# Retimed modulation-unit loads in the closing stages, and the PE clock-keeping matmuls moved from the layer boundaries to the end of the start phase

A Trainium2 kernel in raw Bass, reviewed for correctness before it was run.

## The reference

~~~python
import jax, jax.numpy as jnp
from jax import lax
import numpy as np
D_MODEL = 2048
BATCH = 1
SEQ = 256
DEPTH = 2
CTX_LEN = 256
GRID_W = 64
HEAD_DIM = 128
N_HEADS = (D_MODEL // 2) // HEAD_DIM
N_KV_HEADS = N_HEADS // 4
GQA_GROUP = N_HEADS // N_KV_HEADS
Q_WIDTH = N_HEADS * HEAD_DIM
KV_WIDTH = N_KV_HEADS * HEAD_DIM
N_FOURIER_GROUPS = 4
FOURIER_WIDTH = D_MODEL // 2
FOURIER_GROUP_DIM = FOURIER_WIDTH // N_FOURIER_GROUPS
EVEN_IN_WIDTH = FOURIER_WIDTH + Q_WIDTH + 2 * KV_WIDTH
EVEN_MIX_WIDTH = FOURIER_WIDTH + Q_WIDTH
WINDOW = 128
BLOCK = 128
ATTN_SCALE = HEAD_DIM ** -0.5
ROPE_THETA = 10000.0
ROPE_AXIS_DIM = HEAD_DIM // 2
CONV_WIDTH = 3
CONV_DIM = D_MODEL
D_FF = 4 * D_MODEL
N_MOD = 6
NORM_EPS = 1e-6
NEG_INF = -1e30
kernel_name = "hybrid_fourier_swa_shortconv_dit"
def rmsnorm(t, gain):
    tf = t.astype(jnp.float32)
    tf = tf * lax.rsqrt(jnp.mean(tf * tf, axis=-1, keepdims=True) + NORM_EPS)
    return tf.astype(t.dtype) * gain
def modulate(t, gain, shift, scale):
    return rmsnorm(t, gain) * (1 + scale) + shift
def axial_rope_tables(n_tok):
    rows = n_tok // GRID_W
    row = jnp.repeat(jnp.arange(rows, dtype=jnp.float32), GRID_W)
    col = jnp.tile(jnp.arange(GRID_W, dtype=jnp.float32), rows)
    inv_freq = ROPE_THETA ** (-jnp.arange(0, ROPE_AXIS_DIM, 2, dtype=jnp.float32) / ROPE_AXIS_DIM)
    ang = jnp.stack([row[:, None] * inv_freq, col[:, None] * inv_freq], axis=1)
    return jnp.cos(ang), jnp.sin(ang)
def apply_axial_rope(t, cos, sin):
    b, n, h, _ = t.shape
    tf = t.astype(jnp.float32).reshape(b, n, h, 2, 2, ROPE_AXIS_DIM // 2)
    t1, t2 = tf[..., 0, :], tf[..., 1, :]
    cs, sn = cos[None, :, None], sin[None, :, None]
    out = jnp.stack([t1 * cs - t2 * sn, t2 * cs + t1 * sn], axis=-2)
    return out.reshape(b, n, h, HEAD_DIM).astype(t.dtype)
def to_heads(t, n_heads):
    return t.reshape(t.shape[0], t.shape[1], n_heads, HEAD_DIM)
def fourier_mix(u):
    b, n, _ = u.shape
    ug = u.astype(jnp.float32).reshape(b, n, N_FOURIER_GROUPS, FOURIER_GROUP_DIM)
    y = jnp.fft.fft2(ug, axes=(1, 3)).real * (n * FOURIER_GROUP_DIM) ** -0.5
    return y.reshape(b, n, FOURIER_WIDTH).astype(u.dtype)
def sink_logits(sink):
    return sink.astype(jnp.float32).reshape(N_KV_HEADS, GQA_GROUP, 1, 1)
def sink_softmax(scores, sink_l):
    m = sink_l
    for s in scores:
        m = jnp.maximum(m, s.max(axis=-1, keepdims=True))
    exps = [jnp.exp(s - m) for s in scores]
    den = jnp.exp(sink_l - m)
    for e in exps:
        den = den + e.sum(axis=-1, keepdims=True)
    return [e / den for e in exps]
def band_blocks(t):
    b, n = t.shape[:2]
    tb = t.reshape(b, n // BLOCK, BLOCK, N_KV_HEADS, HEAD_DIM)
    tp = jnp.pad(tb, ((0, 0), (1, 1), (0, 0), (0, 0), (0, 0)))
    return jnp.concatenate([tp[:, :-2], tp[:, 1:-1], tp[:, 2:]], axis=2)
def window_attention(q, k, v, k_ctx, v_ctx, sink):
    b, n = q.shape[:2]
    nb = n // BLOCK
    qb = q.reshape(b, nb, BLOCK, N_KV_HEADS, GQA_GROUP, HEAD_DIM)
    kb, vb = band_blocks(k), band_blocks(v)
    s_loc = jnp.einsum('bnqkgd,bnskd->bnkgqs', qb, kb, preferred_element_type=jnp.float32) * ATTN_SCALE
    s_ctx = jnp.einsum('bnqkgd,bckd->bnkgqc', qb, k_ctx, preferred_element_type=jnp.float32) * ATTN_SCALE
    qi = jnp.arange(BLOCK)[:, None]
    kj = jnp.arange(3 * BLOCK)[None, :]
    kpos = (jnp.arange(nb)[:, None, None] - 1) * BLOCK + kj
    valid = (jnp.abs(kj - BLOCK - qi) <= WINDOW) & (kpos >= 0) & (kpos < n)
    s_loc = jnp.where(valid[None, :, None, None], s_loc, NEG_INF)
    p_loc, p_ctx = sink_softmax([s_loc, s_ctx], sink_logits(sink))
    o = (jnp.einsum('bnkgqs,bnskd->bnqkgd', p_loc.astype(v.dtype), vb)
         + jnp.einsum('bnkgqc,bckd->bnqkgd', p_ctx.astype(v.dtype), v_ctx))
    return o.reshape(b, n, Q_WIDTH)
def context_attention(q_c, k_c, v_c, sink):
    b, m = q_c.shape[:2]
    qg = q_c.reshape(b, m, N_KV_HEADS, GQA_GROUP, HEAD_DIM)
    s = jnp.einsum('bqkgd,bckd->bkgqc', qg, k_c, preferred_element_type=jnp.float32) * ATTN_SCALE
    (p,) = sink_softmax([s], sink_logits(sink))
    o = jnp.einsum('bkgqc,bckd->bqkgd', p.astype(v_c.dtype), v_c)
    return o.reshape(b, m, Q_WIDTH)
def split_even(p):
    return jnp.split(p, [FOURIER_WIDTH, FOURIER_WIDTH + Q_WIDTH, FOURIER_WIDTH + Q_WIDTH + KV_WIDTH], axis=-1)
def short_conv_mix(u, w_in, conv_w, w_out):
    gb, gc, xv = jnp.split(u @ w_in, 3, axis=-1)
    z = gc * xv
    zp = jnp.pad(z, ((0, 0), (1, 1), (0, 0)))
    y = conv_w[0] * zp[:, :-2] + conv_w[1] * zp[:, 1:-1] + conv_w[2] * zp[:, 2:]
    return (gb * y) @ w_out
def sq_relu_mlp(u, w1, w2):
    return jnp.square(jax.nn.relu(u @ w1)) @ w2
def setup_inputs(seed: int = 0) -> dict:
    key = jax.random.key(seed)
    ks = jax.random.split(key, 16)
    n_att = (DEPTH + 1) // 2
    n_conv = DEPTH // 2
    def nrm(k, shape, fan_in):
        return jax.random.normal(k, shape, jnp.float32) * fan_in ** -0.5
    return {
        "x": jax.random.normal(ks[0], (BATCH, SEQ, D_MODEL), jnp.float32),
        "c": jax.random.normal(ks[1], (BATCH, D_MODEL), jnp.float32),
        "ctx": jax.random.normal(ks[2], (BATCH, CTX_LEN, D_MODEL), jnp.float32),
        "c_ctx": jax.random.normal(ks[3], (D_MODEL,), jnp.float32),
        "w_mod": nrm(ks[4], (DEPTH, D_MODEL, N_MOD * D_MODEL), D_MODEL),
        "b_mod": 0.01 * jax.random.normal(ks[5], (DEPTH, N_MOD * D_MODEL), jnp.float32),
        "norm_gains": 1.0 + 0.01 * jax.random.normal(ks[6], (DEPTH, 4, D_MODEL), jnp.float32),
        "att_w_in": nrm(ks[7], (n_att, D_MODEL, EVEN_IN_WIDTH), D_MODEL),
        "att_sink": jax.random.normal(ks[8], (n_att, N_HEADS), jnp.float32),
        "att_w_out": nrm(ks[9], (n_att, EVEN_MIX_WIDTH, D_MODEL), EVEN_MIX_WIDTH),
        "conv_w_in": nrm(ks[10], (n_conv, D_MODEL, 3 * CONV_DIM), D_MODEL),
        "conv_w": nrm(ks[11], (n_conv, CONV_WIDTH, CONV_DIM), CONV_WIDTH),
        "conv_w_out": nrm(ks[12], (n_conv, CONV_DIM, D_MODEL), CONV_DIM),
        "mlp_w1": nrm(ks[13], (DEPTH, D_MODEL, D_FF), D_MODEL),
        "mlp_w2": nrm(ks[14], (DEPTH, D_FF, D_MODEL), D_FF),
    }
def reference(x, c, ctx, c_ctx, w_mod, b_mod, norm_gains, att_w_in, att_sink, att_w_out,
              conv_w_in, conv_w, conv_w_out, mlp_w1, mlp_w2):
    n_tok = x.shape[1]
    cos, sin = axial_rope_tables(n_tok)
    silu_c = jax.nn.silu(c)
    silu_cc = jax.nn.silu(c_ctx)
    h_ctx = ctx
    for l in range(DEPTH):
        g = norm_gains[l]
        is_attn = l % 2 == 0
        ctx_update = any(j % 2 == 0 for j in range(l + 1, DEPTH))
        sh_m, sc_m, gt_m, sh_f, sc_f, gt_f = [t[:, None] for t in
                                              jnp.split(silu_c @ w_mod[l] + b_mod[l], N_MOD, axis=-1)]
        if is_attn or ctx_update:
            csh_m, csc_m, cgt_m, csh_f, csc_f, cgt_f = jnp.split(silu_cc @ w_mod[l] + b_mod[l], N_MOD, axis=-1)
        ux = modulate(x, g[0], sh_m, sc_m)
        if is_attn:
            a = l // 2
            w_in, w_out, sink = att_w_in[a], att_w_out[a], att_sink[a]
            uc = modulate(h_ctx, g[0], csh_m, csc_m)
            if ctx_update:
                f_c, q_c, k_c, v_c = split_even(uc @ w_in)
            else:
                k_c, v_c = jnp.split(uc @ w_in[:, FOURIER_WIDTH + Q_WIDTH:], 2, axis=-1)
            k_c, v_c = to_heads(k_c, N_KV_HEADS), to_heads(v_c, N_KV_HEADS)
            f_x, q_x, k_x, v_x = split_even(ux @ w_in)
            q_x = apply_axial_rope(to_heads(q_x, N_HEADS), cos, sin)
            k_x = apply_axial_rope(to_heads(k_x, N_KV_HEADS), cos, sin)
            v_x = to_heads(v_x, N_KV_HEADS)
            attn_x = window_attention(q_x, k_x, v_x, k_c, v_c, sink)
            mix_x = jnp.concatenate([fourier_mix(f_x), attn_x], axis=-1) @ w_out
            if ctx_update:
                attn_c = context_attention(to_heads(q_c, N_HEADS), k_c, v_c, sink)
                mix_c = jnp.concatenate([fourier_mix(f_c), attn_c], axis=-1) @ w_out
        else:
            m = l // 2
            mix_x = short_conv_mix(ux, conv_w_in[m], conv_w[m], conv_w_out[m])
            if ctx_update:
                mix_c = short_conv_mix(modulate(h_ctx, g[0], csh_m, csc_m), conv_w_in[m], conv_w[m], conv_w_out[m])
        x = x + gt_m * rmsnorm(mix_x, g[1])
        x = x + gt_f * rmsnorm(sq_relu_mlp(modulate(x, g[2], sh_f, sc_f), mlp_w1[l], mlp_w2[l]), g[3])
        if ctx_update:
            h_ctx = h_ctx + cgt_m * rmsnorm(mix_c, g[1])
            h_ctx = h_ctx + cgt_f * rmsnorm(sq_relu_mlp(modulate(h_ctx, g[2], csh_f, csc_f), mlp_w1[l], mlp_w2[l]), g[3])
    return x
_drawn_inputs = setup_inputs
def setup_inputs(seed=0):
    import zlib
    import numpy as np
    out = dict(_drawn_inputs(seed))
    spreads = {}
    factors = {'b_mod': 2.704, 'norm_gains': 3.884, 'att_sink': 8.0}
    for name, (base, spread) in spreads.items():
        noise = np.random.default_rng([zlib.crc32(name.encode()), seed]).standard_normal(out[name].shape)
        drawn = base * np.exp(spread * noise) if base else spread * noise
        out[name] = __import__('jax').numpy.asarray(drawn.astype(out[name].dtype))
    for name, factor in factors.items():
        out[name] = (out[name] * factor).astype(out[name].dtype)
    return out
~~~

## The kernel before

This version passed the check below.

Parts that the change does not touch are left out, as marked.

~~~python
from contextlib import ExitStack
import concourse.bass as bass
from concourse import mybir
F32 = mybir.dt.float32
F32R = mybir.dt.float32r
ALU = mybir.AluOpType
ACT = mybir.ActivationFunctionType
AX_X = mybir.AxisListType.X
RADD = bass.bass_isa.ReduceOp.add
P = 128
D = 2048
T = 256
KC = D // P
GW = 512
SLOTS = 4
CPS = 2
SL = KC // CPS
HEADS, KV_HEADS, HD = 8, 2, 128
GQA = HEADS // KV_HEADS
FG = 4
D_FF = 4 * D
SCALE = float(HD) ** -0.5
EPS_COL, SEL_COL, TAB_FIRST, TAB_W = 256, 258, 260, 2052
HALF = D // 2
UNIT = KC
START_SLABS = 4 * KC
START_F = 3 * KC
EARLY = 8
START_SLOTS = SLOTS + EARLY
PG_Q, PG_KV, PG_F, PG_WO = 0, 2, 3, 5
ATT_COLS = (1024, 1536, 2048, 0, 512)
PG_MLP = (9, 57)
PG_CONV, PG_CO = 41, 53
W_KV, W_F = 2 * SL, 3 * SL
def slab_of(pg):
    return SL * pg
UNITS = [(0, 4, 0), (0, 4, 1), (0, 3, 0), (0, 2, 0), (0, 2, 1), (0, 3, 1), (0, 5, 0),
         (1, 0, 0), (1, 0, 1), (1, 1, 0), (1, 1, 1), (1, 2, 0), (0, 5, 1), (1, 2, 1),
         (1, 3, 0), (1, 3, 1), (1, 4, 0), (1, 4, 1), (1, 5, 0), (1, 5, 1)]
MIX_UNITS = (2, 3)
LATE_UNIT, LATE_SLOTS = 4, 3
DVE_FIRST = 2
POOL_FIRST = 5
COLUMN_UNITS = (5, 17)
GATES = (3, 4, 6, 11, 12, 13, 18, 19)
U_WO, U_MLP0, U_CO, U_MLP1 = 5, 6, 17, 18
PAIRS = KC // 2
UNIT_AT = ((0,), (1,), (), (), (), (2,), (3,), ())
UNIT_EARLY = ((0, ((0,), (1,), (), (2,), (), (3,), (4,), ())), (5, ((0,), (1,), (), (2,), (), (3,), (4,), ())),
              (10, ((0,), (1,), (2,), (), (3,), (4,), (5,), ())), (16, ()))
def sums_before(pg):
    return 2 * pg - 1
def by_tokens(pg):
    return PG_F <= pg < PG_WO + 4 or PG_CO <= pg < PG_CO + 4 or any(
        pg0 <= pg < pg0 + 32 and (pg - pg0) % 8 >= 4 for pg0 in PG_MLP)
def copies_before(pg):
    return 2 * sum(1 for g in range(pg) if g != PG_KV and not by_tokens(g))
def halves_before(pg):
    return pg - (pg > PG_KV)
def pooled_before(un):
    if isinstance(un, int):
        return un - POOL_FIRST - sum(1 for c in COLUMN_UNITS if c < un)
    return un - (POOL_FIRST + 1)
def masks_before(un):
    return pooled_before(un) - sum(1 for g in GATES if POOL_FIRST <= g < un)
def first_slab(un):
    return (un - 3) * UNIT
def unit_col(u):
    l, v, h = UNITS[u]
    return l * 6 * KC + v * KC + h * (KC // 2)
def backbone_program(nc, x_in, c_in, ctx_in, c_ctx, w_mod, b_mod, gains, att_w_in, sink, att_w_out,
                     conv_w_in, conv_w, conv_w_out, mlp_w1, mlp_w2, tables, out):
    with ExitStack() as ctx:
        def sb(name, shape, dt=F32):
            return ctx.enter_context(nc.sbuf_tensor(name, shape, dt))
        def sem(name):
            return ctx.enter_context(nc.semaphore(name))
        x = sb("x", [P, 2, D])
        u = sb("u", [P, KC, 2 * T], F32R)
        with nc.sbuf_tensor("early", [P, EARLY, 1024], F32) as early:
            pass
        h = sb("h", [P, KC, 2 * T], F32R)
        y = sb("y", [P, KC, T])
        fq = sb("fq", [P, KC, T])
        raw = sb("raw", [P, SLOTS, 1024])
        whi = sb("whi", [P, SLOTS, 1024], F32R)
        wlo = sb("wlo", [P, SLOTS, 1024], F32R)
        mraw = sb("mraw", [P, 2, HALF])
        acc = sb("acc", [P, 2, HALF])
        red = sb("red", [P, HALF])
        kv = sb("kv", [P, D])
        tab = sb("tab", [P, TAB_W])
        tmp = [sb(f"tmp{i}", [P, 2, T]) for i in range(2)]
        diag = sb("diag", [P, 4, P])
        st = sb("st", [P, 64])
        junk = sb("junk", [P, GW])
        small = sb("small", [P, 400])
        vt = sb("vt", [P, 12 * KC])
        modc = sb("modc", [P, 2, 2 * KC])
        cs = sb("cs", [P, 2 * KC])
        sg = sb("sg", [P, 2 * KC])
        der = sb("der", [P, KC])
        t8 = sb("t8", [P, KC // 2])
        nsink = sb("nsink", [P, 2, HEADS])
        sinkr = sb("sinkr", [1, HEADS])
        sm = sb("sm", [P, 5, 2 * HEADS])
        ps = ctx.enter_context(nc.psum_tensor("ps", [P, 8, 512], F32))
        ident, ones = tab[:, 0:128], tab[:, 128:256]
        cosT, sinT = tab[:, 260:516], tab[:, 516:772]
        masks = (tab[:, 772:900], tab[:, 900:1028])
        dft = tab[:, 1028:2052].rearrange("p (k n) -> p k n", k=2)
        eps, sel = tab[:, EPS_COL:EPS_COL + 1], tab[:, SEL_COL:SEL_COL + 2]
        crs = junk[:, :].rearrange("p (k m) -> p k m", k=KC)
        cT, gT = small[:, 0:32], small[:, 32:160]
        bT, cwT = small[:, 160:352], small[:, 352:400]
# ... lines 116 to 133 left out
        gate = (kv[:, :], ff[:, 0:D], kv[:, :], ff[:, 0:D])
        bias_row = tab[:, 1028:2052]
        sqj = [ff[:, 2048 + GW * i:2048 + GW * (i + 1)] for i in range(4)]
        mt = [fq[:, 8 + 2 * i:10 + 2 * i, :] for i in range(2)]
# ... lines 138 to 191 left out
        def modc_col(what, which):
            return modc[:, what, :].rearrange("p (c w) -> p c w", w=2)[:, :, which:which + 1]
        def left(slot, half):
            return ps[:, 4 * slot + 2 * half:4 * slot + 2 * half + 2, 0:T]
        def right(slot, half):
            return ps[:, 4 * slot + 2 * half:4 * slot + 2 * half + 2, T:2 * T]
        def two_tiles(bank):
            return ps[:, bank, :].rearrange("p (c t) -> p c t", c=2)
        def row_of(pg, a):
            return ps[:, 4 * (pg % 2) + a, :]
        def turn_bank(slot, b):
            return 4 * slot + (2 + b) % 4
        block = ctx.enter_context(nc.Block())
        @block.sync
        def _(sp):
            def rows(t):
                return t.rearrange("(c p) -> c p", p=P)
            stage = acc[:, 0, :]
            sp.dma_start(tab[:, 0:TAB_FIRST], tables[:, 0:TAB_FIRST]).then_inc(tab_landed, 16)
            sp.dma_start(stage[0:16, 0:128], rows(c_in.rearrange("a d -> (a d)"))).then_inc(small_landed, 16)
            sp.dma_start(stage[16:32, 0:128], rows(c_ctx)).then_inc(small_landed, 16)
# ... lines 213 to 226 left out
            def w_slab(wt, row0, col0, s):
                return wt[bass.ds(row0 + s * CPS * P, CPS * P), bass.ds(col0, GW)].rearrange("(c p) n -> p c n", p=P)
            def load_unit_slab(m, slot, l, k, col0):
                if not (isinstance(m, int) and m < 2):
                    sp.wait_ge(m_used, m - 1)
                sp.dma_start(mraw[:, slot, :], w_mod[l, bass.ds(k * P, P), bass.ds(col0, HALF)]).then_inc(m_landed[slot], 16)
            def group_slabs(wt, row0, col0):
                return lambda s: w_slab(wt, row0, col0, s)
# ... lines 235 to 240 left out
            def stage_loads(w0, wt, row0, col0, un, n_m, l, mcol, ahead, early=False, gate_un=None):
                for i in range(4):
                    source = ahead if i == 3 else out_slab((i + 1) * GW) if wt is None else group_slabs(
                        wt, row0, col0 + (i + 1) * GW)
                    k0, at = UNIT_EARLY[i] if early else (4 * i, UNIT_AT)
                    load_step(w0 + SL * (i + 1), source, first_slab(un) + k0, k0, l, mcol, at if n_m else ())
                    if gate_un is not None and i == 0:
# ... lines 248 to 289 left out
            for w in range(SLOTS, SL):
                att_slab(w)
            sp.dma_start(tab[:, TAB_FIRST:TAB_W], tables[:, TAB_FIRST:TAB_W]).then_inc(tab_landed, 16)
            first_unit_slab(0)
            first_unit_slab(1)
# ... lines 295 to 320 left out
            gate_rows(3)
            stage_loads(slab_of(PG_WO), None, 0, 0, U_WO, 4, 0, mcol(U_WO), group_slabs(mlp_w1[0], 0, 0), True,
                        gate_un=4)
            def mlp_loads(l, u0, loop_units, ahead):
# ... lines 325 to 334 left out
                with sp.Fori(1, 3) as q:
                    quarter(q, q * 2 + u0, loop_units, (1, 1), q * D - HALF, q * D,
                            group_slabs(w1, 0, q * D + D))
                quarter(3, u0 + 6, loop_units, (0, 1), 5 * D + HALF, 2 * D + HALF, ahead, True,
                        (11, 19)[l], (12, None)[l])
            ci, co = conv_w_in[0], conv_w_out[0]
# ... lines 341 to 343 left out
            for t in range(4):
                for j in range(3):
                    wt, col0 = ((ci, 2 * D + t * GW), (ci, t * GW), (ci, D + (t + 1) * GW) if t < 3 else (co, 0))[j]
                    un, k0 = conv_unit(3 * t + j)
                    load_step(slab_of(PG_CONV + 3 * t + j + 1), group_slabs(wt, 0, col0), first_slab(un) + k0, k0, 1,
                              mcol(un))
            stage_loads(slab_of(PG_CO), co, 0, 0, U_CO, 4, 1, mcol(U_CO), group_slabs(mlp_w1[1], 0, 0), True)
            gate_rows(18)
            mlp_loads(1, U_MLP1, 0, None)
            for a in range(2):
                for b in range(4):
                    sp.wait_ge(x_step, 24 + 4 * a + b + 1)
                    sp.dma_start(out[0, a * P:(a + 1) * P, b * 512:(b + 1) * 512],
                                 x[:, a, b * 512:(b + 1) * 512]).then_inc(out_stored, 16)
            sp.wait_ge(out_stored, 16 * 8)
        @block.tensor
        def _(pe):
            stage = acc[:, 0, :]
            pe.wait_ge(tab_landed, 16)
            pe.wait_ge(small_landed, 7 * 16)
            for n, col, dst in ((32, 0, 0), (128, 128, 32), (96, 256, 160), (96, 384, 256), (48, 512, 352)):
                last = pe.transpose(ps[:, 3, dst:dst + n], stage[0:n, col:col + 128], ident[0:n, 0:n])
            last.then_inc(small_t, 1)
            pe.matmul(ps[:, 2, 0:HEADS], ones[0:1, :], sinkr[:, :], start=True, stop=True).then_inc(sink_b, 1)
            def turn_pair(src, d0, b, bank, turned):
                for c in range(2):
                    for a in range(2):
                        k = 2 * b + c
                        last = pe.matmul(ps[:, bank, c * T + a * P:c * T + (a + 1) * P], src[:, a, k * P:(k + 1) * P],
                                         diag[:, d0 + a, :], start=True, stop=True)
                last.then_inc(turned, 1)
            def turn_rows(hv):
                pe.wait_ge(row_copied, hv + 1)
                if hv == 3:
                    pe.wait_ge(modc_step, 1)
                for c in range(8):
                    last = pe.matmul(ps[:, 5 if hv == 2 else 4, hv * 16 + 2 * c:hv * 16 + 2 * c + 2], row[hv % 2][:, c * P:(c + 1) * P],
                                     sel, start=True, stop=True)
                last.then_inc(row_t, 1)
            def beside_slab(w):
                if 0 <= w - PE_TURN_CTX < 8:
                    i = w - PE_TURN_CTX
                    if i == 0:
                        pe.wait_ge(diag_ready, 1)
                    if i >= 2:
                        pe.wait_ge(ctx_copied, i - 1)
                    turn_pair(yt, 2, i, 6 + i % 2, ctx_t)
                if 0 <= w - PE_TURN_X < 8:
                    i = w - PE_TURN_X
                    if i == 0:
                        pe.wait_ge(diag_ready, 2)
                        pe.wait_ge(ctx_copied, 8)
                    if i >= 2:
                        pe.wait_ge(x_copied, i - 1)
                    turn_pair(x, 0, i, 6 + i % 2, x_t)
                if w % KC == PE_TURN_ROWS and w > KC:
                    turn_rows(w // KC - 1)
            def group_slab(pg, slot, src, s):
                for half in range(2):
                    for c in range(CPS):
                        k = s * CPS + c
                        for m in (2 * half, 2 * half + 1):
                            cols = slice(c * GW + m * P, c * GW + (m + 1) * P)
                            bank = ps[:, 4 * slot + m, :]
                            pe.matmul(bank, whi[:, s % SLOTS, cols], src[:, k, :], start=(k == 0), stop=False)
                            last = pe.matmul(bank[:, 0:T], wlo[:, s % SLOTS, cols], src[:, k, 0:T], start=False,
                                             stop=(k == KC - 1))
                    if s == SL - 1 and half == 0:
                        last.then_inc(half_done, 1)
                last.then_inc(slab_used, 1)
            def first_group_slab(s):
                pe.wait_ge(lo_ready, s + 1)
                pe.wait_ge(u_ready, s + 1)
                group_slab(PG_Q, 0, u, s)
            pe.wait_ge(crs_ready, 1)
            for w in range(START_SLABS):
                hv, k = divmod(w, KC)
                beside_slab(w)
                if k == 0 and hv == 1:
                    pe.wait_ge(small_copied, 1)
                    pe.wait_ge(sink_copied, 1)
                if k == 0 and hv == 2:
                    pe.wait_ge(row_copied, 1)
                if k == 0 and hv == 3:
                    pe.wait_ge(x_copied, 8)
                pe.wait_ge(start_landed[start_slot(w)], 16 * start_rounds(w))
                for n in range(2):
                    tile = 32 * ((k + 2 * n) % 4)
                    last = pe.matmul(ps[tile:tile + 32, (0, 2, 0, 6)[hv] + n, :], crs[:, k, :],
                                     start_slab(w)[:, n * 512:(n + 1) * 512], start=(k < 4), stop=(k >= KC - 4),
                                     tile_position=(0, tile))
                last.then_inc(start_used, 1)
                if w in PE_FIRST:
                    first_group_slab(PE_FIRST.index(w))
            turn_rows(3)
            for s in range(SLOTS, SL):
                first_group_slab(s)
            def group(pg, slot, src, slab_waits=None, ahead=None):
                w0 = slab_of(pg)
                for s in range(SL):
                    if ahead is not None:
                        ahead(s)
                    pe.wait_ge(lo_ready, w0 + (s + 1))
                    if slab_waits is not None:
                        slab_waits(s)
                    group_slab(pg, slot, src, s)
            def token_group(pg, slot, src, slab_waits, closing=False, order=tuple(range(SL)), src2=None):
                w0 = slab_of(pg)
                def products(s, a):
                    for c in range(CPS):
                        k = order[s] * CPS + c
                        left_src = src2 if src2 is not None and k >= KC // 2 else src
                        high = left_src[:, k, a * P:(a + 1) * P]
                        low = left_src[:, k, T + a * P:T + (a + 1) * P]
                        cols = slice(c * GW, (c + 1) * GW)
                        o = ps[:, 4 * slot + a, :]
                        first, final = s == 0 and c == 0, s == SL - 1 and c == CPS - 1
                        pe.matmul(o, high, whi[:, s % SLOTS, cols], start=first, stop=False)
                        pe.matmul(o, high, wlo[:, s % SLOTS, cols], start=False, stop=False)
                        last = pe.matmul(o, low, whi[:, s % SLOTS, cols], start=False, stop=final)
                    return last
                def slab_waits_all(s):
                    pe.wait_ge(lo_ready, w0 + (s + 1))
                    if slab_waits is not None:
                        slab_waits(s)
                for s in range(SL - SLOTS if closing else SL):
                    slab_waits_all(s)
                    for a in range(2):
                        last = products(s, a)
                        if s == SL - 1 and a == 0:
                            last.then_inc(half_done, 1)
                    last.then_inc(slab_used, 1)
                if closing:
                    for s in range(SL - SLOTS, SL):
                        slab_waits_all(s)
                        last = products(s, 0)
                    last.then_inc(half_done, 1)
                    for s in range(SL - SLOTS, SL):
                        products(s, 1).then_inc(slab_used, 1)
            def group_kv():
                for s in range(SL):
                    pe.wait_ge(lo_ready, W_KV + s + 1)
                    pe.wait_ge(c_ready, s // 2 + 1)
                    for c in range(CPS):
                        k = s * CPS + c
                        for i, src in enumerate((u, h)):
                            for m in range(2):
                                cols = slice(c * GW + m * P, c * GW + (m + 1) * P)
                                o = ps[:, i, m * T:(m + 1) * T]
                                pe.matmul(o, whi[:, s % SLOTS, cols], src[:, k, 0:T], start=(k == 0 and m == 0),
                                          stop=False)
                                pe.matmul(o, whi[:, s % SLOTS, cols], src[:, k, T:2 * T], start=False, stop=False)
                                pe.matmul(o, wlo[:, s % SLOTS, cols], src[:, k, 0:T], start=False,
                                          stop=(k == KC - 1 and m == 1))
                            for a in range(2):
                                cols = slice(c * GW + 2 * P, (c + 1) * GW)
                                o = ps[:, 2 + i, a * T:(a + 1) * T]
                                high = src[:, k, a * P:(a + 1) * P]
                                low = src[:, k, T + a * P:T + (a + 1) * P]
                                pe.matmul(o, high, whi[:, s % SLOTS, cols], start=(k == 0 and a == 0), stop=False)
                                pe.matmul(o, high, wlo[:, s % SLOTS, cols], start=False, stop=False)
# ... lines 505 to 544 left out
            def scores(un):
# ... lines 546 to 551 left out
                pe.matmul(ps[:, un % 2, :], qh[:, hd, qt * P:(qt + 1) * P], kT[:, hd // GQA, :],
                          start=True, stop=True).then_inc(s_done, 1)
            def turn_probs(un):
                pe.wait_ge(pn_ready, un + 1)
# ... lines 556 to 559 left out
                for kt in range(4):
                    last = pe.transpose(ps[:, 2, kt * P:(kt + 1) * P], prob[un % 2][:, kt * P:(kt + 1) * P],
                                        ident)
                last.then_inc(pt_done, 1)
            def values(hd):
# ... lines 565 to 591 left out
                        trig, kc = divmod(i, 2)
                        last = pe.matmul(ps[:, g % 2, m * T:(m + 1) * T],
                                         dft[:, kc, trig * T + m * P:trig * T + (m + 1) * P],
                                         ucs[g % 2][kc][:, trig * T:(trig + 1) * T], start=(i == 0), stop=(i == 3))
                last.then_inc(fb_done, 1)
            def unit_columns(un):
                src, pick = ((acc[:, 0, :], ones[:, 0:2]), (acc[:, 1, :], ones[:, 0:2]), (mix_row[0], sel))[un]
                for c in range(KC // 2):
                    last = pe.matmul(ps[:, 6, 16 * un + 2 * c:16 * un + 2 * c + 2], src[:, c * P:(c + 1) * P],
                                     pick, start=True, stop=True)
                if un == 2:
                    last.then_inc(columns_done, 1)
            for t in range(24):
                if t < 2 * SL:
                    fourier_slab(t)
                else:
                    stage_dft, g = DFT_ORDER[t - 2 * SL]
                    (channel_dft if stage_dft else token_dft)(g)
                if 0 <= t - 4 < 2 * HEADS:
                    turn_probs(t - 4)
                if 0 <= t - 2 < 2 * HEADS:
                    scores(t - 2)
                if t >= 7 and t % 2 and t // 2 - 3 < HEADS:
                    values(t // 2 - 3)
                for n in mix_slabs(t):
                    mix_slab(n)
                if t == 21:
                    pe.wait_ge(mix_copied, 2)
                    pe.wait_ge(m_used, UNIT)
                if t == 22:
                    pe.wait_ge(m_used, DVE_FIRST * UNIT)
                if t >= 21:
                    unit_columns(t - 21)
            def spread_gate(i, bank):
                pick, rows = ((first_row, mix_row[1]), (ones, late_sum))[i]
                for n in range(2):
                    last = pe.matmul(ps[:, bank + n, :], pick, rows[:, n * 512:(n + 1) * 512], start=True, stop=True)
                last.then_inc(gate_spread, 1)
            def sum_columns(un):
                pe.wait_ge(m_used, first_slab(un) + UNIT)
                pe.wait_ge(mod_ready, un)
                for c in range(KC // 2):
                    last = pe.matmul(ps[:, 6, 2 * c:2 * c + 2], acc[:, un % 2, c * P:(c + 1) * P], ones[:, 0:2],
                                     start=True, stop=True)
                last.then_inc(columns_done, 1)
            def out_waits(s):
                if s == 0:
                    pe.wait_ge(o_ready, HEADS)
                if s == 1:
                    pe.wait_ge(pt_copied, 2 * HEADS)
                    pe.wait_ge(first_row_ready, 1)
                    pe.wait_ge(mix_copied, 2)
                    spread_gate(0, 2)
                if s >= SL // 2:
                    pe.wait_ge(f_ready, s - SL // 2 + 1)
                if s == SL // 2 + 1:
                    pe.wait_ge(mod_ready, 3)
                    pe.wait_ge(late_used, UNIT)
                    spread_gate(1, 6)
            for i in range(4):
                if i >= 2:
                    pe.wait_ge(sum_done, sums_before(PG_WO + i - 1))
                token_group(PG_WO + i, (PG_WO + i) % 2, u,
                            (out_waits, None, None, lambda s: sum_columns(U_WO) if s == 4 else None)[i], closing=(i == 3),
                            order=OUT_ORDER, src2=h)
            def keep_clock(bank, n):
                for _ in range(n):
                    pe.matmul(ps[:, bank, :], ident, tab[:, 0:512], start=True, stop=True)
            def turns(j, slot):
                def turn_half(b, a):
                    for c in range(2):
                        k = 2 * b + c
                        last = pe.matmul(ps[:, turn_bank(slot, b), c * T + a * P:c * T + (a + 1) * P],
                                         x[:, a, k * P:(k + 1) * P], diag[:, a, :], start=True, stop=True)
                    if a:
                        last.then_inc(u_t, 1)
                def turn(b):
                    if b % 2 == 0:
                        pe.wait_ge(x_step, 8 * j + b + 2)
                    if b >= 4:
                        pe.wait_ge(u_shifted, 8 * (j + 1) + b - 3)
                    turn_pair(x, 0, b, turn_bank(slot, b), u_t)
                def ahead(s):
                    if s == 0:
                        for a in range(2):
                            pe.wait_ge(diag_ready, 3 + 2 * j + a)
                            pe.wait_ge(x_step, 8 * j + a + 1)
                            turn_half(0, a)
                            turn_half(1, a)
                            if a == 0:
                                keep_clock(4 * (1 - slot) + 3, 4)
                        turn(2)
                    elif s < SL - 2:
                        turn(s + 2)
                return ahead
            def mlp_groups(l):
                pg0, n0 = PG_MLP[l], 32 * l
                def quarter(q, opened=False):
                    for i in range(4):
                        if not (opened and i == 0):
                            pe.wait_ge(sum_done, q * 16 + sums_before(pg0 + i - 1))
                        start = opened and i == 0
                        group(q * 8 + (pg0 + i), (pg0 + i) % 2, u, as_u_comes((8, 24)[l]) if start else None,
                              turns(2 * l, (pg0 + 1) % 2) if start else None)
                    for i in range(4):
                        pe.wait_ge(sum_done, q * 16 + sums_before(pg0 + 4 + i - 1))
                        token_group(q * 8 + (pg0 + 4 + i), (pg0 + i) % 2, h, lambda s: pe.wait_ge(h_ready, q * 8 + (n0 + s + 1)),
                                    closing=(i == 3 and isinstance(q, int) and q == 3))
                quarter(0, opened=True)
                with pe.Fori(1, 3) as q:
                    quarter(q)
                quarter(3)
            mlp_groups(0)
            for i in range(12):
                if i:
                    pe.wait_ge(sum_done, sums_before(PG_CONV + i - 1))
                group(PG_CONV + i, (PG_CONV + i) % 2, u, None if i else as_u_comes(16),
                      None if i else turns(1, (PG_CONV + 1) % 2))
            for i in range(4):
                pe.wait_ge(sum_done, sums_before(PG_CO + i - 1))
                def slab_waits(s):
                    pe.wait_ge(conv_ready, s + 1)
                    if i == 3 and s == 4:
                        sum_columns(U_CO)
                token_group(PG_CO + i, (PG_CO + i) % 2, h, slab_waits, closing=(i == 3))
            mlp_groups(1)
        @block.scalar
        def _(act):
            def hi(w, s):
                act.wait_ge(w_landed[s], w * 4 + (16 - 4 * s))
                if not (isinstance(w, int) and w < SLOTS):
                    act.wait_ge(slab_used, w - (SLOTS - 1))
                act.activation(whi[:, s, :], raw[:, s, :], ACT.Copy).then_inc(hi_ready, 1)
            def step(w, evict=None, after=None, closing=False):
                for s in range(2 if closing else SL):
                    if s == 3 and evict:
                        evict()
                    hi(w + s, s % SLOTS)
                    if s == 3 and after:
                        after()
                if closing:
                    if evict:
                        evict()
                    if after:
                        after()
            act.wait_ge(small_copied, 1)
            act.activation(sg[:, :], cT, ACT.Exp, scale=-1.0).then_inc(silu_exp, 1)
            act.wait_ge(silu_step, 3)
            act.wait_ge(crs_zero, 1)
            act.activation(crs[:, :, 0:2], cs[:, :].rearrange("p (w k) -> p k w", w=2), ACT.Copy).then_inc(crs_ready, 1)
            def square_rows(n, src, total):
                act.activation(ff[:, n % 2 * D:(n % 2 + 1) * D], src, ACT.Square, accum_out=total).then_inc(sq_ready, 1)
            def root(dst, total):
                act.activation(dst, total, ACT.Sqrt, bias=eps, scale=1.0 / D).then_inc(sd_ready, 1)
            def copy_row(hv):
                act.wait_ge(start_used, UNIT * (hv + 1))
                if hv == 1:
                    act.wait_ge(small_t, 1)
                if hv >= 2:
                    act.wait_ge(row_t, hv - 1)
                bank = (0, 2, 0, 6)[hv]
                act.activation(row[hv % 2].rearrange("p (m n) -> p m n", m=2), ps[:, bank:bank + 2, :],
                               ACT.Copy).then_inc(row_copied, 1)
            act.wait_ge(ctx_landed, 16)
# ... lines 756 to 782 left out
            def context_high(b):
# ... lines 784 to 790 left out
                act.activation(h[:, 4 * b:4 * b + 4, 0:T], fq[:, 4 * b:4 * b + 4, :], ACT.Copy).then_inc(c_hi, 1)
            def right_halves(pg, slot, step_q=0):
                for half in range(2):
                    if half == 0:
# ... lines 795 to 797 left out
                    if pg >= 1:
                        act.wait_ge(sum_done, step_q * 16 + (sums_before(pg) + half - (1 if pg > PG_KV + 1 else 2)
                                                             if pg > PG_KV else 2 * pg + half - 1))
                    act.activation(tmp[half][:, :, :], right(slot, half), ACT.Copy).then_inc(b_copied, 1)
            def rope_swap(r):
                act.wait_ge(sum_done, 1 + r)
# ... lines 804 to 990 left out
        def _(dve):
# ... lines 992 to 1040 left out
            def stage_units(un, n_m, i, parity, early=False):
                k0, at = UNIT_EARLY[i] if early else (4 * i, UNIT_AT)
                def f(s):
                    if n_m and s < len(at):
# ... lines 1045 to 1048 left out
            def finish_unit(un, col, masks=None):
                dve.wait_ge(unit_summed, pooled_before(un) + 1)
                dve.wait_ge(mod_ready, un)
                blocks = red[:, :].rearrange("p (c f) -> p c f", f=P)
                dve.tensor_tensor(blocks, blocks, ident.unsqueeze(1).broadcast_to([P, KC // 2, P]),
                                  ALU.mult).then_inc(unit_masked, 1)
                dve.wait_ge(unit_masked, (masks_before(un) if masks is None else masks) + 1)
# ... lines 1056 to 1106 left out
            def diagonals(d0, r):
                dve.tensor_scalar(diag[:, d0, :], ident, r[:, 0:1], None, ALU.mult)
                dve.tensor_scalar(diag[:, d0 + 1, :], ident, r[:, 1:2], None, ALU.mult).then_inc(diag_ready, 1)
            def both(a):
                return a.unsqueeze(2).broadcast_to([P, KC, 2])
# ... lines 1112 to 1166 left out
            def context_low(b):
                c = fq[:, 4 * b:4 * b + 4, :]
                dve.wait_ge(c_hi, b + 1)
                dve.tensor_tensor(h[:, 4 * b:4 * b + 4, T:2 * T], c, h[:, 4 * b:4 * b + 4, 0:T],
                                  ALU.subtract).then_inc(c_ready, 1)
            def add_halves(pg, slot, half, dst):
                dve.wait_ge(b_copied, copies_before(pg) + half + 1)
                dve.tensor_tensor(dst, left(slot, half), tmp[half][:, :, :], ALU.add).then_inc(sum_done, 1)
            def rope(r, dst):
                dve.wait_ge(sum_done, 1 + r)
# ... lines 1177 to 1319 left out
            def row_norm(j, a):
# ... lines 1321 to 1341 left out
                reciprocal_root(n + 2, r_x[:, col], sd_x[:, col])
                dve.tensor_scalar(diag[:, a, :], ident, r_x[:, col], None, ALU.mult).then_inc(diag_ready, 1)
            for s in range(SLOTS, SL):
                lo(slab_of(PG_WO) + s, s % SLOTS)
            def out_units(un):
                return lambda i: stage_units(un, 4, i, un % 2, True)
            last_stage(0, PG_WO, out_units(U_WO), slab_of(PG_MLP[0]), False, ((3,), (4,), (), (5,)))
            def boundary(j, scale, gain, shift, w0):
# ... lines 1350 to 1355 left out
                gs, sh = der[:, :].unsqueeze(2), vt[:, shift:shift + KC].unsqueeze(2)
                slot = (w0 // SL + 1) % 2
                n0 = 8 * (j + 1)
                def shifted(b):
                    dve.wait_ge(u_t, 8 * j + b + 1)
                    if b >= 2:
                        dve.wait_ge(u_ready, n0 + b - 1)
                    shift_pair(n0 + b, gs, sh, mt[b % 2], two_tiles(turn_bank(slot, b)))
                def low(b):
                    dve.wait_ge(u_shifted, n0 + b + 1)
# ... lines 1366 to 1376 left out
            def mlp(l, u0, loop_units):
# ... lines 1378 to 1425 left out
                w1_steps(0, u0, 4)
                w2_steps(0, u0 + 1, 4, True)
                finish(u0)
                with dve.Fori(1, 3) as q:
# ... lines 1430 to 1438 left out
                def closing_units(i):
                    return stage_units(u0 + 7, loop_units, i, 1, True)
                last_stage(1 + 2 * l, pg0 + 28, closing_units, slab_of(PG_CONV) if l == 0 else None, True,
                           ((), (u0 + 6,)) if loop_units else ())
            boundary(0, 4 * KC, 2 * KC, 3 * KC, slab_of(PG_MLP[0]))
# ... lines 1444 to 1532 left out
OUT_ORDER = tuple((s + SL // 2) % SL for s in range(SL))
DFT_ORDER = ((0, 0), (0, 1), (1, 0), (0, 2), (1, 1), (0, 3), (1, 2), (1, 3))
MIX_COPIES = (10, 18)
LATE_AT = {18: (0, 1), 19: (2, 3), 20: (4, 5), 21: (6, 7, 8), 22: (9, 10, 11), 23: (12, 13, 14), 24: (15,)}
FIRST_SLABS = (((), (), (), (), (0,), (), (), (1,)), ((2,), (3,), (4,), (5,), (6,), (), (), (7,)))
FIRST_LOADS = {16: (2,), 19: (3,), 20: (4,), 21: (5,), 22: (6,), 23: (7,), 24: (8,), 27: (9,), 28: (10,), 29: (11,),
# ... lines 1539 to 1541 left out
LOAD_CTX, LOAD_X = 3, 5
PE_TURN_CTX, PE_TURN_X, PE_TURN_ROWS = 8, 20, 1
PE_FIRST = (54, 56, 58, 60)
def conv_unit(i):
    return 14 + i // 4, 4 * (i % 4)
MOD_NEEDED = (6, 11, 18)
# ... lines 1548 to 1572 left out
_INS = ["x", "c", "ctx", "c_ctx", "w_mod", "b_mod", "norm_gains", "att_w_in", "att_sink", "att_w_out", "conv_w_in",
        "conv_w", "conv_w_out", "mlp_w1", "mlp_w2"]
def kernel(**inputs):
# ... lines 1576 to 1582 left out
    args = [nc.dram_tensor(n, a.shape, _mybir.dt.from_np(a.dtype), kind="ExternalInput").ap()
            for n, a in arrays.items()]
    args.append(nc.dram_tensor("out_0_dram", (1, T, D), F32, kind="ExternalOutput").ap())
# ... lines 1586 to 1589 left out
~~~

## The change

The change spreads the sixteen slabs of an early modulation unit as 6, 6 and 4 over the first three stages instead of 5, 5 and 6, so that the unit finishes sooner and leaves the end of the third stage free. It also moves the dummy matmuls that keep the tensor engine's clock up. They leave the normalisation turns at the layer boundaries and run once after the last start row is turned, where the engine would otherwise idle until the remaining slabs of the first projection arrive.

~~~diff
--- before.py
+++ after.py
@@ -45,10 +45,10 @@
 GATES = (3, 4, 6, 11, 12, 13, 18, 19)
 U_WO, U_MLP0, U_CO, U_MLP1 = 5, 6, 17, 18
 PAIRS = KC // 2
 UNIT_AT = ((0,), (1,), (), (), (), (2,), (3,), ())
-UNIT_EARLY = ((0, ((0,), (1,), (), (2,), (), (3,), (4,), ())), (5, ((0,), (1,), (), (2,), (), (3,), (4,), ())),
-              (10, ((0,), (1,), (2,), (), (3,), (4,), (5,), ())), (16, ()))
+UNIT_EARLY = ((0, ((0,), (1,), (), (2,), (3,), (4,), (5,), ())), (6, ((0,), (1,), (), (2,), (3,), (4,), (5,), ())),
+              (12, ((0,), (1,), (2,), (3,), (), (), (), ())), (16, ()))
 def sums_before(pg):
     return 2 * pg - 1
 def by_tokens(pg):
     return PG_F <= pg < PG_WO + 4 or PG_CO <= pg < PG_CO + 4 or any(
@@ -410,8 +410,11 @@
                                              stop=(k == KC - 1))
                     if s == SL - 1 and half == 0:
                         last.then_inc(half_done, 1)
                 last.then_inc(slab_used, 1)
+            def keep_clock(bank, n):
+                for _ in range(n):
+                    pe.matmul(ps[:, bank, :], ident, tab[:, 0:512], start=True, stop=True)
             def first_group_slab(s):
                 pe.wait_ge(lo_ready, s + 1)
                 pe.wait_ge(u_ready, s + 1)
                 group_slab(PG_Q, 0, u, s)
@@ -435,8 +438,9 @@
                 last.then_inc(start_used, 1)
                 if w in PE_FIRST:
                     first_group_slab(PE_FIRST.index(w))
             turn_rows(3)
+            keep_clock(7, 4)
             for s in range(SLOTS, SL):
                 first_group_slab(s)
             def group(pg, slot, src, slab_waits=None, ahead=None):
                 w0 = slab_of(pg)
@@ -653,11 +657,8 @@
                     pe.wait_ge(sum_done, sums_before(PG_WO + i - 1))
                 token_group(PG_WO + i, (PG_WO + i) % 2, u,
                             (out_waits, None, None, lambda s: sum_columns(U_WO) if s == 4 else None)[i], closing=(i == 3),
                             order=OUT_ORDER, src2=h)
-            def keep_clock(bank, n):
-                for _ in range(n):
-                    pe.matmul(ps[:, bank, :], ident, tab[:, 0:512], start=True, stop=True)
             def turns(j, slot):
                 def turn_half(b, a):
                     for c in range(2):
                         k = 2 * b + c
@@ -677,10 +678,8 @@
                             pe.wait_ge(diag_ready, 3 + 2 * j + a)
                             pe.wait_ge(x_step, 8 * j + a + 1)
                             turn_half(0, a)
                             turn_half(1, a)
-                            if a == 0:
-                                keep_clock(4 * (1 - slot) + 3, 4)
                         turn(2)
                     elif s < SL - 2:
                         turn(s + 2)
                 return ahead
~~~

## The check

The check is the build for the chip, then a run in the instruction-level simulator with its race detector on. The run must end, and the outputs must be finite and agree with the reference within bounds. The ways it can end:

A. it passes
B. a data race: two accesses to the same memory (SBUF, PSUM or DRAM) that nothing orders, a PSUM bank conflict among them
C. a semaphore race: a wait that different increments can meet, or an increment or clear that is not ordered with a wait and can change what the wait sees
D. deadlock or hang: instructions wait on each other for ever, whether the build finds the cycle, the simulator stops, or the run times out
E. NaN or inf turns up in an output or on the way
F. wrong values: finite, but they differ from the reference by more than the check allows
G. a read of memory that was never written or still holds another tile's data, or an access out of bounds
H. the build refuses the kernel: no space, an operand or instruction that the hardware rules do not allow, or a check of the builder such as low-precision accumulation
I. the chip stops the program with an error

## The review, before the run

**Unit schedule.** `UNIT_EARLY` is read by the loader (`stage_loads`) and by the vector engine (`stage_units`), both through `k0, at`.
- Stage 0 has `k0` 0 and offsets 0..5, giving slabs 0–5. Stage 1 has `k0` 6, giving 6–11. Stage 2 has `k0` 12 and offsets 0..3, giving 12–15. Stage 3 is empty.
- That is sixteen slabs, each once and in order, and each of the first three rows has eight entries.
- `m_used` totals are unchanged, and `sum_columns` still waits for `first_slab(un) + UNIT` in the fourth group.

**Deadlock through the two `mraw` slots.** The loader waits `m_used >= m - 1`, so slab m needs slab m-2 consumed.
- In the densest run (offsets 2, 3, 4, 5 at steps 3 to 6), offset 4 at step 5 needs offset 2 from step 3, and offset 5 at step 6 needs offset 3 from step 4.
- In stage 2, offset 3 at step 3 needs offset 1 from step 1.
- The slab needed always belongs to an earlier step, whose weights are already issued. No cycle appears.

**Removal from `turns`.** The dropped matmuls signalled no semaphore, and their bank is reopened with `start=True`. Nothing depended on them. The definition now precedes its only use.

**PSUM bank 7 at the new place.**
- The start products of `hv == 3` use banks 6 and 7, and ScalarE drains them in `copy_row(3)`.
- `turn_rows(3)` waits `row_copied` 4 before `keep_clock(7, 4)`, so that read is finished.
- The x turns in banks 6 and 7 are closed by `pe.wait_ge(x_copied, 8)`.
- `PG_Q` uses banks 0–3, and group 1 later reopens bank 7 in PE order. The bank is safe.

**Operands of `keep_clock` at the new place. This deserves the least trust.** The matmul streams `tab[:, 0:512]`, but the table arrives in two DMAs.
- The first, `tab[:, 0:TAB_FIRST]`, covers columns 0–259.
- The second, `tab[:, TAB_FIRST:TAB_W]`, covers 260–2051 and is issued only after `for w in range(SLOTS, SL): att_slab(w)`. It brings `tab_landed` to 32.
- The tensor engine's only wait on that semaphore before this point is `pe.wait_ge(tab_landed, 16)` at its start. Columns 260–511, part of `cosT`, are therefore not covered.

No other edge closes this.
- `turn_rows(3)` waits on `row_copied` 4, which follows the start products, and on `modc_step` 1, which guards the earlier rows in bank 4. Neither needs the second table DMA.
- `lo_ready` and `u_ready` for slabs 0–3 concern weights and modulated tokens.
- The rope that needs `cosT` comes after group `PG_Q`, hence after these matmuls.
- At the old place, past attention and the output projection, the table had long been consumed. The move dropped that transitive order.

**Timing.**
- By start slab 60 the tensor engine has waited for `lo_ready` 4. That plausibly frees the loader to issue slabs 4–7 and then the table.
- The table is 1792 × 4 × 128 bytes, about 0.9 MB, behind four slabs of 512 KiB. At about 360 GB/s the tail of that queue takes several microseconds.
- `keep_clock` exists to fill the wait for slab 4, which is ahead of the table in the queue. The read most likely falls while the table DMA is in flight.
- The Trainium skill's "DMA: Bandwidth & Descriptors" says data has landed only at the full semaphore count, and here nothing else orders the transfer.
- Even if the DMA happened to land first, the read would still be unordered with the write.

**Values.** Bank 7 is overwritten before anyone reads it, so the output would probably be right. The simulator may instead object to a read of memory that was never written, in columns 260–511, because `tab` has no earlier writer there. With the race detector on, the unordered DMA write and PE read is the likelier first report. A wait for `tab_landed` 32, or a source within columns 0–259, would remove the conflict.

Chances: A 0.07, B 0.66, C 0.02, D 0.03, E 0.09, F 0.02, G 0.10, H 0.01, I 0.00.

Forecast: B

## The result

The version failed with a data race.

~~~text
RaceCondition: Single-core race (core 0)
READ(tab) without proper synchronization with prior op WRITE(tab) that updates tab_landed to 32, but this READ only waited on tab_landed >= 16. The prior op is SDMA packets on HWDGE queue of SP (qSPDynamicHW) engines 0,1,2,3,4,5,6,7,8,9,10,11,12,13,14,15 (#82 on engine 0).
Prior Instruction I-194 :  SP DMACopy out=[dt.float32@tab_set+260:[[2052, 128], [1, 1792]]] in=[dt.float32@tables_dram_set+260:[[2052, 128], [1, 1792]]] queue=qSPDynamicHW mode=Copy oob_is_err=True cce_op=AluOpType.bypass single_packet=False ant_dge_precooked=True  update:S[tab_landed]+=16
Current Instruction I-3382 :  PE Matmult out=[dt.float32@ps_set+3584:[[4096, 128], [1, 512]]] in=[dt.float32@tab_set:[[2052, 128], [1, 512]], dt.float32@tab_set:[[2052, 128], [1, 128]]] start_tensor_calc=True stop_tensor_calc=True tile_size=(128, 128) tile_position=(0, 0) 
~~~

## The repair

A later version passed the same check. Against the failing version:

~~~diff
--- before.py
+++ after.py
@@ -405,21 +405,21 @@
                         for m in (2 * half, 2 * half + 1):
                             cols = slice(c * GW + m * P, c * GW + (m + 1) * P)
                             bank = ps[:, 4 * slot + m, :]
                             pe.matmul(bank, whi[:, s % SLOTS, cols], src[:, k, :], start=(k == 0), stop=False)
                             last = pe.matmul(bank[:, 0:T], wlo[:, s % SLOTS, cols], src[:, k, 0:T], start=False,
                                              stop=(k == KC - 1))
                     if s == SL - 1 and half == 0:
                         last.then_inc(half_done, 1)
                 last.then_inc(slab_used, 1)
-            def keep_clock(bank, n):
+            def keep_clock(bank, n, wide=512):
                 for _ in range(n):
-                    pe.matmul(ps[:, bank, :], ident, tab[:, 0:512], start=True, stop=True)
+                    pe.matmul(ps[:, bank, 0:wide], ident, tab[:, 0:wide], start=True, stop=True)
             def first_group_slab(s):
                 pe.wait_ge(lo_ready, s + 1)
                 pe.wait_ge(u_ready, s + 1)
                 group_slab(PG_Q, 0, u, s)
             pe.wait_ge(crs_ready, 1)
             for w in range(START_SLABS):
                 hv, k = divmod(w, KC)
                 beside_slab(w)
                 if k == 0 and hv == 1:
@@ -433,19 +433,19 @@
                 for n in range(2):
                     tile = 32 * ((k + 2 * n) % 4)
                     last = pe.matmul(ps[tile:tile + 32, (0, 2, 0, 6)[hv] + n, :], crs[:, k, :],
                                      start_slab(w)[:, n * 512:(n + 1) * 512], start=(k < 4), stop=(k >= KC - 4),
                                      tile_position=(0, tile))
                 last.then_inc(start_used, 1)
                 if w in PE_FIRST:
                     first_group_slab(PE_FIRST.index(w))
             turn_rows(3)
-            keep_clock(7, 4)
+            keep_clock(7, 8, T)
             for s in range(SLOTS, SL):
                 first_group_slab(s)
             def group(pg, slot, src, slab_waits=None, ahead=None):
                 w0 = slab_of(pg)
                 for s in range(SL):
                     if ahead is not None:
                         ahead(s)
                     pe.wait_ge(lo_ready, w0 + (s + 1))
                     if slab_waits is not None:
~~~

## Which parts matter

Each of these was run through the same check:

- only the part of the repair at lines 414 to 416 (from `def keep_clock(bank, n):`) of the failing version: failed with a data race, as before

## Why

The fault is the new call `keep_clock(7, 4)` after `turn_rows(3)`, together with what that function streams: `tab[:, 0:512]`.

The tables in `tab` arrive in two DMAs on the SP queue.
- The first is `tab[:, 0:TAB_FIRST]`. With `TAB_FIRST` 260 it covers columns 0 to 259 and brings `tab_landed` to 16.
- The second is `tab[:, TAB_FIRST:TAB_W]`, columns 260 to 2051. It is issued after `for w in range(SLOTS, SL): att_slab(w)` and brings `tab_landed` to 32.

The dummy matmul reads columns 0 to 511, so 252 of its 512 columns (260 to 511, part of `cosT`) come from the second DMA. The tensor engine had waited only with `pe.wait_ge(tab_landed, 16)` at its start. None of the waits shown between there and `keep_clock(7, 4)` carries the second table load.

The tool reports this pair. The write starts at `tab_set+260` with 1792 columns. The read starts at `tab_set` with 512 columns and "only waited on tab_landed >= 16". The output offset `ps_set+3584` is 7 × 512, which is bank 7, so the reader is the moved call.

The same source was safe at its old place, the layer boundary, as the passing earlier version shows. Many stages of work lay between the table load and that read. The move took the read ahead of the ordering it had relied on without naming it.

In the repair, the effective change is the width at the call, `keep_clock(7, 8, T)`. With `T` 256 the matmul reads `tab[:, 0:256]`, and `ident` is columns 0 to 127. All of it lies in the first DMA, which the wait for 16 covers, so the two accesses no longer share a byte. This cures the race and does not merely silence the check.

The new `wide` parameter in the definition lets the call pass the width. The run of parts shows that the definition is not enough by itself: the call still takes the default 512, and the check failed with a data race as before. The call alone was not run; with the two-parameter definition, its third argument would be refused.

Raising the count from 4 to 8 has no bearing on the race. It keeps the streamed columns equal: 4 × 512 = 8 × 256 = 2048. Narrowing the output to `0:wide` keeps its shape equal to the source's. Keeping 4 narrow matmuls was not run.

The new `UNIT_EARLY` and the removal of the call in `turns` stand unchanged in the version that passed, so neither causes this fault.

A wait for `tab_landed` 32 before the dummies should also order the pair, at the price of idling the engine that they were meant to keep busy. It was not run.

The evidence does not settle whether the table had in fact landed when the read happened. The report rests on missing ordering.

## On a chip

Probably only the checker objects: the matmul might stream stale or half-written `cosT` columns, but its product goes to bank 7 as scratch, and `group_slab` reopens its banks with `start=(k == 0)` over all 512 columns. This rests on the printed code; the lines between the dummies and the next use of bank 7 are partly left out, and no chip run is shown.

## The review in hindsight

The review was right in both cause and letter. The deciding step was to compare the columns a moved instruction reads with the columns each DMA delivers: "Columns 260–511, part of `cosT`, are therefore not covered." It then looked for another edge, found none, and named the two remedies, one of which the repair uses.

One link was firmer than the print allows. It says of the waits in `turn_rows(3)`, including the one on `modc_step`, "Neither needs the second table DMA", but the code that raises `modc_step` is among the lines left out. The tool message bears the conclusion out.

Its clearance of `UNIT_EARLY`, of the `mraw` slots and of bank 7 agrees with the repaired version, which keeps those parts and passes.

## What to carry to other kernels

When an instruction moves earlier, check the ordering of every operand again, including constants that were long resident at the old place. If a constant tile arrives in several DMAs on one semaphore, compare the exact columns read with the columns covered by the count waited for. Check also that a count below the total can stand for the first DMA: by the Trainium skill's "DMA: Bandwidth & Descriptors", two DMAs in flight together on one semaphore can fill each other's count, so the later one has to be issued after the first has landed. An instruction whose result is thrown away still reads its inputs, and the race detector holds it to the same rule.
